# A change to a kernel

A Trainium2 kernel in Tile. Each change is traced through the code before it is run; then its result is given, and at the end why.

## The inputs

From the reference program:

~~~python
D_MODEL = 2048
BATCH = 1
SEQ = 512
DEPTH = 1
MEM_LEN = 256
DA_HEADS = 4
DA_HEAD_DIM = 128
DA_V_DIM = 2 * DA_HEAD_DIM
RET_HEADS = 4
RET_QK_DIM = 128
RET_V_DIM = 256
MIX_WIDTH = DA_HEADS * DA_V_DIM + RET_HEADS * RET_V_DIM
COL_SIZES = (
    DA_HEADS * 2 * DA_HEAD_DIM,
    DA_HEADS * 2 * DA_HEAD_DIM,
    DA_HEADS * DA_V_DIM,
    RET_HEADS * RET_QK_DIM,
    RET_HEADS * RET_QK_DIM,
    RET_HEADS * RET_V_DIM,
    RET_HEADS * RET_V_DIM,
)
IN_COLS = sum(COL_SIZES)
XATTN_HEADS = 4
XATTN_HEAD_DIM = D_MODEL // XATTN_HEADS
D_FF = ((8 * D_MODEL + 3 * 256 - 1) // (3 * 256)) * 256
BLOCK = 128
CHUNK = 128
NORM_EPS = 1e-6
NEG_INF = -1e30
kernel_name = "hybrid_diffattn_retention_block"
_drawn_inputs = setup_inputs
def setup_inputs(seed: int = 0) -> dict:
    key = jax.random.key(seed)
    ks = jax.random.split(key, 24)
    f32 = jnp.float32
    def w(k, shape, fan_in):
        return jax.random.normal(k, shape, f32) * fan_in ** -0.5
    def gain(k, shape):
        return 1.0 + 0.02 * jax.random.normal(k, shape, f32)
    return {
        "x": jax.random.normal(ks[0], (BATCH, SEQ, D_MODEL), f32),
        "mem": jax.random.normal(ks[1], (BATCH, MEM_LEN, D_MODEL), f32),
        "norm_mix_g": gain(ks[2], (DEPTH, D_MODEL)),
        "w_in": w(ks[3], (DEPTH, D_MODEL, IN_COLS), D_MODEL),
        "lambda_q1": 0.1 * jax.random.normal(ks[4], (DEPTH, DA_HEAD_DIM), f32),
        "lambda_k1": 0.1 * jax.random.normal(ks[5], (DEPTH, DA_HEAD_DIM), f32),
        "lambda_q2": 0.1 * jax.random.normal(ks[6], (DEPTH, DA_HEAD_DIM), f32),
        "lambda_k2": 0.1 * jax.random.normal(ks[7], (DEPTH, DA_HEAD_DIM), f32),
        "da_subln_g": gain(ks[8], (DEPTH, DA_V_DIM)),
        "w_o": w(ks[9], (DEPTH, MIX_WIDTH, D_MODEL), MIX_WIDTH),
        "norm_x_g": gain(ks[10], (DEPTH, D_MODEL)),
        "norm_mem_g": gain(ks[11], (DEPTH, D_MODEL)),
        "w_xq": w(ks[12], (DEPTH, D_MODEL, D_MODEL), D_MODEL),
        "w_xk": w(ks[13], (DEPTH, D_MODEL, D_MODEL), D_MODEL),
        "w_xv": w(ks[14], (DEPTH, D_MODEL, D_MODEL), D_MODEL),
        "w_xo": w(ks[15], (DEPTH, D_MODEL, D_MODEL), D_MODEL),
        "norm_ffn_g": gain(ks[16], (DEPTH, D_MODEL)),
        "w_gate": w(ks[17], (DEPTH, D_MODEL, D_FF), D_MODEL),
        "w_up": w(ks[18], (DEPTH, D_MODEL, D_FF), D_MODEL),
        "w_down": w(ks[19], (DEPTH, D_FF, D_MODEL), D_FF),
        "norm_f_g": gain(ks[20], (D_MODEL,)),
    }
def setup_inputs(seed=0):
    import zlib
    import numpy as np
    out = dict(_drawn_inputs(seed))
    spreads = {}
    factors = {'lambda_q1': 6.996,
     'da_subln_g': 5.815,
     'norm_x_g': 8.0,
     'norm_mem_g': 8.0,
     'norm_ffn_g': 4.615,
     'norm_f_g': 2.872}
    for name, (base, spread) in spreads.items():
        noise = np.random.default_rng([zlib.crc32(name.encode()), seed]).standard_normal(out[name].shape)
        drawn = base * np.exp(spread * noise) if base else spread * noise
        out[name] = __import__('jax').numpy.asarray(drawn.astype(out[name].dtype))
    for name, factor in factors.items():
        out[name] = (out[name] * factor).astype(out[name].dtype)
    return out
~~~

## The kernel

This version passes the check below.

~~~python
import math
from contextlib import ExitStack
import numpy as np
import concourse.bass as bass
import concourse.tile as tile
from concourse import mybir
from concourse.masks import make_identity
from concourse._compat import with_exitstack
F32 = mybir.dt.float32
F32R = mybir.dt.float32r
I32 = mybir.dt.int32
AF = mybir.ActivationFunctionType
ALU = mybir.AluOpType
AX = mybir.AxisListType
PSUM = bass.MemoryType.PSUM
DRAM = bass.MemoryType.DRAM
P = 128
D = 2048
KT = D // P
T = 512
NT = T // P
MEM = 256
MT = MEM // P
HEADS = 4
DFF = 5632
NB = DFF // 512
EPS = 1e-6
LAM_INIT = 0.8 - 0.6 * math.exp(-0.3 * 0)
C_DQ, C_DK, C_DV, C_RQ, C_RK, C_RV, C_RG = 0, 1024, 2048, 3072, 3584, 4096, 5120
SM = 128 ** -0.5
SX = 512 ** -0.5
LOADS_AHEAD = 5
SPLITS_AHEAD = 2
G_MIX, G_X, G_FFN, G_SUB, G_LAM = 0, 16, 32, 48, 50
NG = 54
def alibi_table():
    slopes = (2.0 ** (-8.0 * np.arange(1, HEADS + 1) / HEADS)).astype(np.float32)
    q = np.arange(P)[:, None]
    u = np.arange(T)[None, :]
    dist = q + (T - P) - u
    out = np.where(dist[None] >= 0, -slopes[:, None, None].astype(np.float64) * dist[None], -1e30)
    return (out / SM).astype(np.float32)
def decay_table():
    lg = np.log(1.0 - 2.0 ** (-5.0 - np.arange(HEADS))).astype(np.float32).astype(np.float64)
    j = np.arange(P)[:, None]
    t = np.arange(-P, T)[None, :]
    e = t - j
    out = np.where(e[None] >= 0, np.exp(lg[:, None, None] * np.maximum(e, 0)[None]), 0.0)
    return (out * SM).astype(np.float32)
@with_exitstack
def hybrid_block_kernel(ctx, tc, x, mem, norm_mix_g, w_in, lq1, lk1, lq2, lk2, subln_g, w_o, norm_x_g,
                        norm_mem_g, w_xq, w_xk, w_xv, w_xo, norm_ffn_g, w_gate, w_up, w_down, norm_f_g,
                        alibi, decay, out):
    nc = tc.nc
    x, mem, w_in, w_o = x[0], mem[0], w_in[0], w_o[0]
    w_xq, w_xk, w_xv, w_xo = w_xq[0], w_xk[0], w_xv[0], w_xo[0]
    w_gate, w_up, w_down, out = w_gate[0], w_up[0], w_down[0], out[0]
    ctx.enter_context(tc.manual_schedule())
    const = ctx.enter_context(tc.tile_pool(name="const", bufs=1))
    res = ctx.enter_context(tc.tile_pool(name="res", bufs=1))
    wp = ctx.enter_context(tc.tile_pool(name="wp", bufs=1))
    dram = ctx.enter_context(tc.tile_pool(name="dram", bufs=1, space=DRAM))
    ps_acc = ctx.enter_context(tc.tile_pool(name="ps_acc", bufs=4, space=PSUM))
    ps_aux = ctx.enter_context(tc.tile_pool(name="ps_aux", bufs=4, space=PSUM))
    def acc(name="acc"):
        return ps_acc.tile([P, 512], F32, tag="acc", name=name)
    def aux(name="aux"):
        return ps_aux.tile([P, 512], F32, tag="aux", name=name)
    phase = ExitStack()
    mp = phase.enter_context(tc.tile_pool(name="mp", bufs=1))
    ident = const.tile([P, P], F32, name="ident")
    make_identity(nc, ident)
    ones = const.tile([P, P], F32, name="ones")
    nc.vector.memset(ones, 1.0)
    gmrow = mp.tile([KT, P], F32, name="gmrow")
    nc.scalar.dma_start(out=gmrow, in_=norm_mem_g[0].rearrange("(k p) -> k p", p=P))
    grow = mp.tile([NG, P], F32, name="grow")
    for at, g in ((G_MIX, norm_mix_g), (G_X, norm_x_g), (G_FFN, norm_ffn_g)):
        nc.gpsimd.dma_start(out=grow[at:at + KT, :], in_=g[0].rearrange("(k p) -> k p", p=P))
    nc.gpsimd.dma_start(out=grow[G_SUB:G_SUB + 2, :], in_=subln_g[0].rearrange("(k p) -> k p", p=P))
    for n, v in enumerate((lq1, lk1, lq2, lk2)):
        nc.gpsimd.dma_start(out=grow[G_LAM + n:G_LAM + n + 1, :], in_=v)
    gm_ps = aux("gm_ps")
    nc.tensor.transpose(gm_ps[:, :KT], gmrow, ident[:KT, :KT])
    gm = const.tile([P, KT], F32, name="gm")
    nc.vector.tensor_copy(gm, gm_ps[:, :KT])
    gc = const.tile([P, NG], F32, name="gc")
    lam2 = const.tile([P, 2], F32, name="lam2")
    elam = const.tile([P, 2], F32, name="elam")
    lam = const.tile([P, 1], F32, name="lam")
    gsub = const.tile([P, 2], F32, name="gsub")
    def gains():
        g_ps = aux("g_ps")
        nc.tensor.transpose(g_ps[:, :NG], grow, ident[:NG, :NG])
        nc.vector.tensor_copy(gc, g_ps[:, :NG])
        for n in range(2):
            a = G_LAM + 2 * n
            nc.vector.tensor_tensor(out=lam2[:, n:n + 1], in0=gc[:, a:a + 1], in1=gc[:, a + 1:a + 2], op=ALU.mult)
        nc.vector.tensor_scalar(out=gsub, in0=gc[:, G_SUB:G_SUB + 2], scalar1=float(1.0 - LAM_INIT), scalar2=None,
                                op0=ALU.mult)
        yield
        l_ps = aux("l_ps")
        nc.tensor.matmul(l_ps[:, :2], ones, lam2, start=True, stop=True)
        nc.scalar.activation(elam, l_ps[:, :2], AF.Exp)
        nc.vector.scalar_tensor_tensor(out=lam, in0=elam[:, 0:1], scalar=float(LAM_INIT), in1=elam[:, 1:2],
                                       op0=ALU.add, op1=ALU.subtract)
    def tmp():
        return wp.tile([P, T], F32, tag="tmp", name="tmp", bufs=2)
    def split(hi, lo, src, scale=None):
        if scale is None:
            nc.scalar.copy(hi, src)
            nc.vector.tensor_tensor(out=lo, in0=src, in1=hi.bitcast(F32), op=ALU.subtract)
        else:
            nc.scalar.activation(hi, src, AF.Copy, scale=scale)
            nc.vector.scalar_tensor_tensor(out=lo, in0=src, scalar=scale, in1=hi.bitcast(F32),
                                           op0=ALU.mult, op1=ALU.subtract)
    def mm3(out_ap, lhs, rhs, first, last):
        (lh, ll), (rh, rl) = lhs, rhs
        nc.tensor.matmul(out_ap, lh, rh, start=first, stop=False)
        nc.tensor.matmul(out_ap, lh, rl, start=False, stop=False)
        nc.tensor.matmul(out_ap, ll, rh, start=False, stop=last)
    def rsqrt(dst, ss, n, pool):
        w = dst.shape[-1]
        v = pool.tile([P, w], F32, tag="rs_v", name="rs_v")
        nh = pool.tile([P, w], F32, tag="rs_h", name="rs_h")
        y = pool.tile([P, w], I32, tag="rs_y", name="rs_y")
        t = pool.tile([P, w], F32, tag="rs_t", name="rs_t")
        nc.vector.tensor_scalar(out=v, in0=ss, scalar1=1.0 / n, scalar2=EPS, op0=ALU.mult, op1=ALU.add)
        nc.vector.tensor_scalar(out=y, in0=v.bitcast(I32), scalar1=-0.5, scalar2=1597463007.0,
                                op0=ALU.mult, op1=ALU.add)
        nc.vector.tensor_scalar(out=nh, in0=v, scalar1=-0.5, scalar2=None, op0=ALU.mult)
        yf = y.bitcast(F32)
        for it in range(3):
            nc.vector.tensor_tensor(out=t, in0=yf, in1=yf, op=ALU.mult)
            nc.vector.tensor_tensor(out=t, in0=t, in1=nh, op=ALU.mult)
            nc.vector.scalar_tensor_tensor(out=dst if it == 2 else yf, in0=t, scalar=1.5, in1=yf,
                                           op0=ALU.add, op1=ALU.mult)
    def across(dst, cols, pool):
        b_ps = aux("b_ps")
        n = cols.shape[-1]
        for t in range(n):
            dg = pool.tile([P, P], F32, tag="diag", name="diag", bufs=2)
            nc.vector.tensor_scalar(out=dg, in0=ident, scalar1=cols[:, t:t + 1], scalar2=None, op0=ALU.mult)
            nc.tensor.matmul(b_ps[:, t * P:(t + 1) * P], ones, dg, start=True, stop=True)
        nc.vector.tensor_copy(dst, b_ps[:, :n * P])
    def token_sums(dst, sq):
        s_ps = aux("s_ps")
        n = dst.shape[-1]
        for t in range(n):
            nc.tensor.matmul(s_ps[:, t:t + 1], sq[:, t * P:(t + 1) * P], ones[:, 0:1], start=True, stop=True)
        nc.vector.tensor_copy(dst, s_ps[:, :n])
    plan = []
    raws, halves, side = {}, {}, []
    count = {"load": 0, "split": 0, "acc": 0}
    def load(i):
        raw = wp.tile([P, 1024], F32, tag="raw", name="raw", bufs=4)
        raws[i] = raw
        for view, src in plan[i]["src"](raw):
            nc.sync.dma_start(out=view, in_=src)
    def halve(i):
        raw = raws.pop(i)
        hi = wp.tile([P, 1024], F32R, tag="hi", name="hi", bufs=3)
        lo = wp.tile([P, 1024], F32R, tag="lo", name="lo", bufs=3)
        split(hi, lo, raw)
        halves[i] = (hi, lo)
    def step_side():
        for g in list(side):
            if next(g, "end") == "end":
                side.remove(g)
    def drain():
        while side:
            step_side()
    def load_more(upto):
        while count["load"] < min(upto, len(plan)):
            load(count["load"])
            count["load"] += 1
    def split_more(upto):
        while count["split"] < min(upto, len(plan)):
            halve(count["split"])
            count["split"] += 1
    def run_plan():
        for i, c in enumerate(plan):
            for f in c["early"]:
                f()
            load_more(i + LOADS_AHEAD)
            split_more(i + SPLITS_AHEAD)
            for f in c["before"]:
                f()
            c["use"](*halves.pop(i))
            if c["evac"] is not None:
                c["evac"]()
            step_side()
            if c["hook"] is not None:
                side.append(c["hook"]())
    def add(src, use, evac, hook):
        plan.append({"src": src, "use": use, "evac": evac, "hook": hook, "early": [], "before": []})
    def cols_chunk(w, k0, nk, *pieces):
        width = sum(n for _, n in pieces)
        def srcs(raw):
            v = raw.rearrange("p (k n) -> p k n", k=nk)
            at = 0
            for c0, n in pieces:
                yield v[:, :, at:at + n], w[k0:k0 + nk * P, c0:c0 + n].rearrange("(k p) n -> p k n", p=P)
                at += n
        assert nk * width == 1024
        return srcs
    def order(nk, nbanks, last):
        return [(a, b) for a in range(nbanks if last else nk) for b in range(nk if last else nbanks)]
    def feature_major(w, pieces, nk_total, rhs_of, n_moving, finish, hook=None, row0=0, bank=acc):
        width = sum(n for _, n in pieces)
        nk = 1024 // width
        nout = width // P
        banks = {}
        for k0 in range(0, nk_total, nk):
            last = k0 + nk >= nk_total
            def use(hi, lo, k0=k0, last=last):
                rhs = [rhs_of(k0 + kk) for kk in range(nk)]
                for a, b in order(nk, nout, last):
                    kk, o = (b, a) if last else (a, b)
                    if k0 == 0 and kk == 0:
                        banks[o] = bank(name="fm")
                    c = kk * width + o * P
                    mm3(banks[o][:, :n_moving], (hi[:, c:c + P], lo[:, c:c + P]), rhs[kk],
                        k0 + kk == 0, k0 + kk == nk_total - 1)
            add(cols_chunk(w, row0 + k0 * P, nk, *pieces), use,
                (lambda: [finish(o, banks[o]) for o in range(nout)]) if last else None, hook if last else None)
    def token_major(w, pieces, nk_total, lhs_of, ntok, finish, hook=None, row0=0):
        width = sum(n for _, n in pieces)
        nk = 1024 // width
        banks = {}
        for k0 in range(0, nk_total, nk):
            last = k0 + nk >= nk_total
            def use(hi, lo, k0=k0, last=last):
                for a, b in order(nk, ntok, last):
                    kk, t = (b, a) if last else (a, b)
                    if k0 == 0 and kk == 0:
                        banks[t] = acc(name="tm")
                    c = kk * width
                    mm3(banks[t][:, :width], lhs_of(k0 + kk, t), (hi[:, c:c + width], lo[:, c:c + width]),
                        k0 + kk == 0, k0 + kk == nk_total - 1)
            add(cols_chunk(w, row0 + k0 * P, nk, *pieces), use,
                (lambda: [finish(t, banks[t]) for t in range(ntok)]) if last else None, hook if last else None)
    xT = [res.tile([P, T], F32, name=f"xT{k}") for k in range(KT)]
    ah = [res.tile([P, T], F32R, name=f"ah{k}") for k in range(KT)]
    al = [res.tile([P, T], F32R, name=f"al{k}") for k in range(KT)]
    ssq = const.tile([P, T], F32, name="ssq")
    rx = const.tile([P, NT], F32, name="rx")
    xk_d = dram.tile([HEADS * P, 4 * MEM], F32, name="xk_d")
    h_d = dram.tile([HEADS * MEM, D], F32, name="h_d")
    def act_rhs(k):
        return ah[k], al[k]
    def act_lhs(k, t):
        return ah[k][:, t * P:(t + 1) * P], al[k][:, t * P:(t + 1) * P]
    mh = [mp.tile([P, MEM], F32R, name=f"mh{k}") for k in range(KT)]
    ml = [mp.tile([P, MEM], F32R, name=f"ml{k}") for k in range(KT)]
    ss_m = mp.tile([P, MT, 4], F32, name="ss_m")
    rm = mp.tile([P, MT], F32, name="rm")
    rm_bc = mp.tile([P, MEM], F32, name="rm_bc")
    def load_mem(g):
        for t in range(MT):
            nc.sync.dma_start(out=xT[MT * g + t], in_=mem[t * P:(t + 1) * P, g * 512:(g + 1) * 512])
    def turn_mem(k0):
        m_ps = aux("m_ps")
        for k2 in range(2):
            for t in range(MT):
                c = (k0 + k2) % 4 * P
                nc.tensor.transpose(m_ps[:, (k2 * MT + t) * P:(k2 * MT + t + 1) * P],
                                    xT[MT * (k0 // 4) + t][:, c:c + P], ident)
        for k2 in range(2):
            k = k0 + k2
            split(mh[k], ml[k], m_ps[:, k2 * MEM:(k2 + 1) * MEM], gm[:, k:k + 1])
    def start():
        load_mem(0)
        load_more(2)
        load_mem(1)
        load_more(4)
        load_mem(2)
        load_mem(3)
        turn_mem(0)
        split_more(1)
    def mem_stats():
        for g in range(4):
            for t in range(MT):
                junk = tmp()
                nc.scalar.activation(junk, xT[MT * g + t], AF.Square, accum_out=ss_m[:, t, g:g + 1])
            yield
        sm2 = mp.tile([P, MT], F32, name="sm2")
        nc.vector.tensor_reduce(out=sm2, in_=ss_m, op=ALU.add, axis=AX.X)
        rsqrt(rm, sm2, D, mp)
        yield
        across(rm_bc, rm, mp)
        yield
    def mem_rhs(k):
        return mh[k], ml[k]
    xv = {}
    def plan_memory(h):
        def fin_v(o, ps):
            if o == 0:
                xv[h] = (mp.tile([P, 4, MEM], F32R, tag="xvh", name="xvh", bufs=1),
                         mp.tile([P, 4, MEM], F32R, tag="xvl", name="xvl", bufs=1))
            split(xv[h][0][:, o, :], xv[h][1][:, o, :], ps[:, :MEM])
        def fin_k(o, ps):
            kst = mp.tile([P, MEM], F32, tag="kst", name="kst", bufs=2)
            nc.vector.tensor_tensor(out=kst, in0=ps[:, :MEM], in1=rm_bc, op=ALU.mult)
            nc.sync.dma_start(out=xk_d[h * P:(h + 1) * P, o * MEM:(o + 1) * MEM], in_=kst)
        feature_major(w_xv, [(h * 512, 512)], KT, mem_rhs, MEM, fin_v)
        feature_major(w_xk, [(h * 512, 512)], KT, mem_rhs, MEM, fin_k)
        for c0 in range(0, D, 512):
            def fin_h(t, ps, c0=c0):
                hst = mp.tile([P, 512], F32, tag="hst", name="hst", bufs=3)
                nc.scalar.activation(hst, ps, AF.Copy, scale=rm[:, t:t + 1])
                r0 = h * MEM + t * P
                nc.scalar.dma_start(out=h_d[r0:r0 + P, c0:c0 + 512], in_=hst)
            def lhs(k, t):
                return xv[h][0][:, k, t * P:(t + 1) * P], xv[h][1][:, k, t * P:(t + 1) * P]
            token_major(w_xo, [(c0, 512)], 4, lhs, MT, fin_h, row0=h * 512)
    ss_x = mp.tile([P, NT, 8], F32, name="ss_x")
    def prepare_x():
        yield from mem_stats()
        yield from gains()
        stages = {}
        def fetch(g):
            stages[g] = mp.tile([P, NT, 256], F32, tag="stage", name="x_st", bufs=2)
            nc.sync.dma_start(out=stages[g], in_=x[:, g * 256:(g + 1) * 256].rearrange("(t p) c -> p t c", p=P))
        fetch(0)
        yield
        yield
        for g in range(8):
            st = stages.pop(g)
            if g < 7:
                fetch(g + 1)
            banks = []
            for kk in range(2):
                t_ps = aux("xt_ps")
                for t in range(NT):
                    nc.tensor.transpose(t_ps[:, t * P:(t + 1) * P], st[:, t, kk * P:(kk + 1) * P], ident)
                banks.append(t_ps)
                yield
                nc.vector.tensor_copy(xT[g * 2 + kk], banks[kk])
            for t in range(NT):
                junk = tmp()
                nc.scalar.activation(junk[:, :256], st[:, t, :], AF.Square, accum_out=ss_x[:, t, g:g + 1])
                if t % 2:
                    yield
        sx4 = mp.tile([P, NT], F32, name="sx4")
        nc.vector.tensor_reduce(out=sx4, in_=ss_x, op=ALU.add, axis=AX.X)
        rsqrt(rx, sx4, D, mp)
        yield
        r_bc = mp.tile([P, T], F32, name="r_bc")
        across(r_bc, rx, mp)
        yield
        for k in range(KT):
            xn = tmp()
            nc.vector.tensor_tensor(out=xn, in0=xT[k], in1=r_bc, op=ALU.mult)
            yield
            split(ah[k], al[k], xn, gc[:, G_MIX + k:G_MIX + k + 1])
            yield
    live = {}
    pool = {}
    def half_pair(tag, shape, bufs=1):
        return (pool[0].tile(shape, F32R, tag=tag + "h", name=tag + "h", bufs=bufs),
                pool[0].tile(shape, F32R, tag=tag + "l", name=tag + "l", bufs=bufs))
    def sub(pair, *idx):
        return pair[0][idx], pair[1][idx]
    def plan_values(h):
        def fin_v(t, ps):
            if t == 0:
                live["v", h] = half_pair("v", [P, NT, 256])
            split(*sub(live["v", h], slice(None), t), ps[:, :256])
        def fin_vg(t, ps):
            fin_v(t, ps)
            if t == 0:
                live["g", h] = pool[0].tile([P, NT, 256], F32, tag="gate", name="gate", bufs=1)
            nc.scalar.activation(live["g", h][:, t, :], ps[:, 256:], AF.Silu)
        if h < 4:
            token_major(w_in, [(C_DV + h * 256, 256)], KT, act_lhs, NT, fin_v)
        else:
            r = h - 4
            token_major(w_in, [(C_RV + r * 256, 256), (C_RG + r * 256, 256)], KT, act_lhs, NT, fin_vg)
    def plan_qk(h):
        def fin_diff(o, ps):
            if o == 0:
                live["qk", h] = half_pair("qk", [P, 4, T])
            split(*sub(live["qk", h], slice(None), o), ps)
        if h < 4:
            feature_major(w_in, [(C_DQ + h * 256, 256), (C_DK + h * 256, 256)], KT, act_rhs, T, fin_diff,
                          hook=lambda: diff_head(h))
        else:
            r = h - 4
            feature_major(w_in, [(C_RQ + r * P, P), (C_RK + r * P, P)], KT, act_rhs, T, fin_diff,
                          hook=lambda: ret_head(h))
    def head_norm(om, ss):
        rs = pool[0].tile([P, NT], F32, tag="rs", name="rs", bufs=1)
        rsqrt(rs, ss, 256, pool[0])
        return rs
    def to_mixed(h, om, scale):
        mx = half_pair("mx", [P, 2, T])
        live["mx", h] = mx
        banks = []
        for e in range(2):
            t_ps = aux("mx_ps")
            for t in range(NT):
                nc.tensor.transpose(t_ps[:, t * P:(t + 1) * P], om[:, t, e * P:(e + 1) * P], ident)
            banks.append(t_ps)
        yield
        for e in range(2):
            split(mx[0][:, e, :], mx[1][:, e, :], banks[e], scale(e))
    def diff_head(h):
        qk = live["qk", h]
        tab = pool[0].tile([P, 640], F32, tag="tab", name="tab", bufs=1)
        nc.sync.dma_start(out=tab[:, :T], in_=alibi[h])
        om = pool[0].tile([P, NT, 256], F32, tag="om", name="om", bufs=1)
        ss = pool[0].tile([P, NT], F32, tag="ss", name="ss", bufs=1)
        stage = {}
        def scores(i):
            nk = max(256, (i + 1) * P)
            banks = []
            for c in range(2):
                s_ps = aux("s_ps")
                mm3(s_ps[:, :nk], sub(qk, slice(None), c, slice(i * P, (i + 1) * P)),
                    sub(qk, slice(None), 2 + c, slice(0, nk)), True, True)
                banks.append(s_ps)
            stage["s", i] = banks
        def exps(i):
            n = (i + 1) * P
            e = pool[0].tile([P, 2, (P, 2 * P, T, T)[i]], F32, tag=("e3", "e1", "gate", "e3")[i], name="e", bufs=1)
            st = pool[0].tile([P, 8], F32, tag="st", name="st", bufs=4)
            for c in range(2):
                nc.vector.tensor_tensor_reduce(out=e[:, c, :n], in0=stage["s", i][c][:, :n], in1=tab[:, T - n:T],
                                               op0=ALU.add, op1=ALU.max, scale=SM, scalar=-3e38,
                                               accum_out=st[:, c:c + 1])
            nc.vector.tensor_scalar(out=st[:, 2:4], in0=st[:, 0:2], scalar1=-1.0, scalar2=None, op0=ALU.mult)
            for c in range(2):
                nc.scalar.activation(e[:, c, :n], e[:, c, :n], AF.Exp, bias=st[:, 2 + c:3 + c],
                                     accum_out=st[:, 4 + c:5 + c])
            stage["e", i] = (e, st)
        def combine(i):
            n = (i + 1) * P
            e, st = stage["e", i]
            nc.vector.reciprocal(st[:, 6:8], st[:, 4:6])
            nc.vector.tensor_scalar(out=e[:, 1, :n], in0=e[:, 1, :n], scalar1=st[:, 7:8], scalar2=lam,
                                    op0=ALU.mult, op1=ALU.mult)
            nc.vector.scalar_tensor_tensor(out=e[:, 0, :n], in0=e[:, 0, :n], scalar=st[:, 6:7],
                                           in1=e[:, 1, :n], op0=ALU.mult, op1=ALU.subtract)
        def turn(i):
            e, _ = stage.pop(("e", i))
            t_ps = aux("at_ps")
            for j in range(i + 1):
                nc.tensor.transpose(t_ps[:, j * P:(j + 1) * P], e[:, 0, j * P:(j + 1) * P], ident)
            stage["t", i] = t_ps
        def halve_weights(i):
            n = (i + 1) * P
            stage["a", i] = half_pair("at" if i % 2 else "at0", [P, n])
            split(*stage["a", i], stage.pop(("t", i))[:, :n])
        def values(i):
            v, at = live["v", h], stage.pop(("a", i))
            o_ps = aux("o_ps")
            for j in range(i + 1):
                mm3(o_ps[:, :256], sub(at, slice(None), slice(j * P, (j + 1) * P)), sub(v, slice(None), j),
                    j == 0, j == i)
            stage["o", i] = o_ps
        def collect(i):
            o_ps = stage.pop(("o", i))
            nc.vector.tensor_copy(om[:, i, :], o_ps[:, :256])
            junk = tmp()[:, :256]
            nc.scalar.activation(junk, o_ps[:, :256], AF.Square, accum_out=ss[:, i:i + 1])
        steps = ((0, scores), (3, turn), (5, values), (1, exps), (2, combine), (4, halve_weights), (6, collect))
        for n in range(NT + 6):
            for late, f in steps:
                if 0 <= n - late < NT:
                    f(n - late)
            yield
        rs = head_norm(om, ss)
        for t in range(NT):
            nc.vector.tensor_scalar(out=om[:, t, :], in0=om[:, t, :], scalar1=rs[:, t:t + 1], scalar2=None,
                                    op0=ALU.mult)
        yield
        yield from to_mixed(h, om, lambda e: gsub[:, e:e + 1])
    def ret_head(h):
        qk = live["qk", h]
        tab = pool[0].tile([P, 640], F32, tag="tab", name="tab", bufs=1)
        nc.sync.dma_start(out=tab, in_=decay[h - 4])
        om = pool[0].tile([P, NT, 256], F32, tag="om", name="om", bufs=1)
        ss = pool[0].tile([P, NT], F32, tag="ss", name="ss", bufs=1)
        rts, all_banks, outs = [], [], []
        for p in range(2):
            nj = 2 * p + 2
            i0 = p * 256
            banks = []
            for j in range(nj):
                if j % 2 == 0:
                    banks.append(aux("rs_ps"))
                mm3(banks[-1][:, (j % 2) * 256:(j % 2 + 1) * 256], sub(qk, slice(None), 1, slice(j * P, (j + 1) * P)),
                    sub(qk, slice(None), 0, slice(i0, i0 + 256)), True, True)
            all_banks.append(banks)
        yield
        for p in range(2):
            nj = 2 * p + 2
            i0 = p * 256
            st = pool[0].tile([P, nj, 256], F32, tag=("e1", "e3")[p], name="rst", bufs=1)
            rt = half_pair("at" if p else "at0", [P, nj, 256])
            for j in range(nj):
                a = i0 - j * P + P
                nc.vector.tensor_tensor(out=st[:, j, :], in0=all_banks[p][j // 2][:, (j % 2) * 256:(j % 2 + 1) * 256],
                                        in1=tab[:, a:a + 256], op=ALU.mult)
            yield
            split(rt[0], rt[1], st)
            rts.append(rt)
            yield
        while ("g", h) not in live:
            yield
        yield
        v = live["v", h]
        for p in range(2):
            o_ps = aux("ro_ps")
            for ii in range(2):
                i = 2 * p + ii
                for j in range(i + 1):
                    mm3(o_ps[:, ii * 256:(ii + 1) * 256], sub(rts[p], slice(None), j, slice(ii * P, (ii + 1) * P)),
                        sub(v, slice(None), j), j == 0, j == i)
            outs.append(o_ps)
        yield
        for p in range(2):
            nc.vector.tensor_copy(om[:, 2 * p:2 * p + 2, :], outs[p].rearrange("p (i c) -> p i c", i=2))
            for ii in range(2):
                junk = tmp()[:, :256]
                nc.scalar.activation(junk, outs[p][:, ii * 256:(ii + 1) * 256], AF.Square,
                                     accum_out=ss[:, 2 * p + ii:2 * p + ii + 1])
        rs = head_norm(om, ss)
        gate = live["g", h]
        for t in range(NT):
            nc.vector.scalar_tensor_tensor(out=om[:, t, :], in0=om[:, t, :], scalar=rs[:, t:t + 1],
                                           in1=gate[:, t, :], op0=ALU.mult, op1=ALU.mult)
        yield
        yield from to_mixed(h, om, lambda e: None)
    def plan_wo(h, done=None):
        for c0 in range(0, D, 512):
            def fin(o, ps, c0=c0):
                k = c0 // P + o
                nc.vector.tensor_tensor(out=xT[k], in0=xT[k], in1=ps, op=ALU.add)
                if done is not None:
                    done(k)
            feature_major(w_o, [(c0, 512)], 2, lambda k: sub(live["mx", h], slice(None), k), T, fin, row0=h * 256)
    prep = {"done": KT, "ready": 0, "gen": None}
    def prepare(at):
        prep.update(done=0, ready=0)
        for k in range(KT):
            while prep["ready"] <= k:
                yield
            split(ah[k], al[k], xT[k], gc[:, at + k:at + k + 1])
            prep["done"] = k + 1
            square(k)
            if k % 2:
                yield
        yield
        st4 = wp.tile([P, NT], F32, tag="st4", name="st4", bufs=1)
        token_sums(st4, ssq)
        yield
        rsqrt(rx, st4, D, wp)
    def square(k):
        if k == 0:
            nc.scalar.activation(ssq, xT[k], AF.Square)
        else:
            sq = tmp()
            nc.scalar.activation(sq, xT[k], AF.Square)
            nc.vector.tensor_tensor(out=ssq, in0=ssq, in1=sq, op=ALU.add)
    def start_prepare(at):
        prep["gen"] = prepare(at)
        side.append(prep["gen"])
        next(prep["gen"])
    def prepared_rhs(k):
        while prep["done"] <= k:
            next(prep["gen"])
        return ah[k], al[k]
    marks = []
    def plan_xq(h):
        def fin(o, ps):
            if o == 0:
                live["xq"] = half_pair("xq", [P, 4, T])
            split(*sub(live["xq"], slice(None), o), ps)
        def fetch():
            live["raw"] = pool[0].tile([P, 4, MEM], F32, tag="xe", name="xkr", bufs=1)
            nc.sync.dma_start(out=live["raw"].rearrange("p o m -> p (o m)"), in_=xk_d[h * P:(h + 1) * P, :])
        def halve_keys():
            live["xk"] = half_pair("xk", [P, 4, MEM])
            split(*live["xk"], live["raw"])
        feature_major(w_xq, [(h * 512, 512)], KT, prepared_rhs, T, fin, hook=lambda: cross_head(h))
        marks.append((len(plan) - 3, fetch))
        marks.append((len(plan) - 1, halve_keys))
    def cross_head(h):
        xk = live["xk"]
        xq = live["xq"]
        banks = []
        for i in range(NT):
            if i % 2 == 0:
                banks.append(aux("xs_ps"))
            for d in range(4):
                mm3(banks[-1][:, (i % 2) * MEM:(i % 2 + 1) * MEM], sub(xq, slice(None), d, slice(i * P, (i + 1) * P)),
                    sub(xk, slice(None), d), d == 0, d == 3)
        yield
        sc = pool[0].tile([P, 5, NT], F32, tag="xst", name="xst", bufs=1)
        nc.vector.tensor_scalar(out=sc[:, 0, :], in0=rx, scalar1=float(SX), scalar2=None, op0=ALU.mult)
        e = pool[0].tile([P, NT, MEM], F32, tag="xe", name="xe", bufs=1)
        for b in range(2):
            nc.vector.tensor_reduce(out=sc[:, 1, 2 * b:2 * b + 2], in_=banks[b].rearrange("p (i m) -> p i m", i=2),
                                    op=ALU.max, axis=AX.X)
        nc.vector.scalar_tensor_tensor(out=sc[:, 2, :], in0=sc[:, 1, :], scalar=-1.0, in1=sc[:, 0, :],
                                       op0=ALU.mult, op1=ALU.mult)
        for i in range(NT):
            nc.scalar.activation(e[:, i, :], banks[i // 2][:, (i % 2) * MEM:(i % 2 + 1) * MEM], AF.Exp,
                                 scale=sc[:, 0, i:i + 1], bias=sc[:, 2, i:i + 1], accum_out=sc[:, 3, i:i + 1])
        yield
        nc.vector.reciprocal(sc[:, 4, :], sc[:, 3, :])
        for i in range(NT):
            nc.vector.tensor_scalar(out=e[:, i, :], in0=e[:, i, :], scalar1=sc[:, 4, i:i + 1], scalar2=None,
                                    op0=ALU.mult)
        banks = []
        for m in range(MT):
            t_ps = aux("xt_ps")
            for i in range(NT):
                nc.tensor.transpose(t_ps[:, i * P:(i + 1) * P], e[:, i, m * P:(m + 1) * P], ident)
            banks.append(t_ps)
        yield
        pt = live["pt"]
        for m in range(MT):
            split(*sub(pt, slice(None), h * MT + m), banks[m])
        live["pt_done"] = h
    def pt_rhs(k):
        while live["pt_done"] < k // MT:
            step_side()
        return sub(live["pt"], slice(None), k)
    def plan_xo():
        for c0 in range(0, D, 512):
            def fin(o, ps, c0=c0):
                k = c0 // P + o
                nc.vector.tensor_tensor(out=xT[k], in0=xT[k], in1=ps, op=ALU.add)
                prep["ready"] = k + 1
            feature_major(h_d, [(c0, 512)], HEADS * MT, pt_rhs, T, fin)
    turns = [0]
    def alternate():
        turns[0] += 1
        return (acc, aux)[turns[0] % 2 == 0]
    def plan_gate(b):
        def fin(o, ps):
            t = tmp()
            nc.vector.tensor_tensor(out=t, in0=ps, in1=live["r_bc"], op=ALU.mult)
            s = pool[0].tile([P, T], F32, tag=f"gs{o}", name="gs", bufs=1)
            nc.scalar.activation(s, t, AF.Silu)
            nc.vector.tensor_tensor(out=s, in0=s, in1=live["r_bc"], op=ALU.mult)
            live["s", o] = s
        feature_major(w_gate, [(b * 512, 512)], KT, prepared_rhs, T, fin, bank=alternate())
    def plan_up(b):
        def fin(o, ps):
            if o == 0:
                live["a"] = half_pair("a", [P, 4, T])
            s = live["s", o]
            nc.vector.tensor_tensor(out=s, in0=ps, in1=s, op=ALU.mult)
            split(*sub(live["a"], slice(None), o), s)
        feature_major(w_up, [(b * 512, 512)], KT, prepared_rhs, T, fin, bank=alternate())
    def plan_down(b):
        for c0 in range(0, D, 512):
            def fin(o, ps, c0=c0):
                k = c0 // P + o
                nc.vector.tensor_tensor(out=xT[k], in0=xT[k], in1=ps, op=ALU.add)
                prep["ready"] = k + 1
            feature_major(w_down, [(c0, 512)], 4, lambda k: sub(live["a"], slice(None), k), T, fin, row0=b * 512,
                          bank=alternate())
    def last_weights():
        raw = {}
        def fetch(j):
            raw[j] = wp.tile([P, 1024], F32, tag="raw", name="raw", bufs=4)
            r0, c0 = (NB - 1) * 512 + j % 2 * 256, j // 2 * 512
            nc.sync.dma_start(out=raw[j].rearrange("p (k n) -> p k n", k=2),
                              in_=w_down[r0:r0 + 256, c0:c0 + 512].rearrange("(k p) n -> p k n", p=P))
        fetch(0)
        fetch(1)
        yield
        for j in range(KT // 2):
            for kk in range(2):
                split(ah[2 * j + kk], al[2 * j + kk], raw[j][:, kk * 512:(kk + 1) * 512])
            if j + 2 < KT // 2:
                fetch(j + 2)
            yield
    def turn_residual():
        live["y"] = [pool[0].tile([P, D], F32, name=f"y{t}") for t in range(NT)]
        for k0 in range(0, KT, 4):
            for t in range(NT):
                t_ps = acc("y_ps")
                for k in range(4):
                    nc.tensor.transpose(t_ps[:, k * P:(k + 1) * P], xT[k0 + k][:, t * P:(t + 1) * P], ident)
                nc.vector.tensor_copy(live["y"][t][:, k0 * P:k0 * P + 512], t_ps)
                if t % 2:
                    yield
        for c in range(4):
            nc.gpsimd.dma_start(out=xT[c], in_=norm_f_g[c * 512:(c + 1) * 512].partition_broadcast(P))
    def finish():
        a = live["a"]
        for t in range(NT):
            y = live["y"][t]
            ss = wp.tile([P, 4], F32, tag="yss", name="yss", bufs=2)
            banks = [(aux if t % 2 else acc)("y") for c in range(4)]
            for u, v in order(4, 4, t > 0):
                k, c = (v, u) if t else (u, v)
                w = 4 * c + k
                mm3(banks[c], (a[0][:, k, t * P:(t + 1) * P], a[1][:, k, t * P:(t + 1) * P]), (ah[w], al[w]),
                    k == 0, k == 3)
            for c in range(4):
                yc = y[:, c * 512:(c + 1) * 512]
                nc.vector.tensor_tensor(out=yc, in0=yc, in1=banks[c], op=ALU.add)
                sq = tmp()
                nc.scalar.activation(sq, yc, AF.Square, accum_out=ss[:, c:c + 1])
                nc.vector.tensor_tensor(out=yc, in0=yc, in1=xT[c], op=ALU.mult)
            s1 = wp.tile([P, 1], F32, tag="ys1", name="ys1", bufs=2)
            nc.vector.tensor_reduce(out=s1, in_=ss, op=ALU.add, axis=AX.X)
            rsqrt(rx[:, t:t + 1], s1, D, wp)
            for c in range(4):
                yc = y[:, c * 512:(c + 1) * 512]
                if c % 2:
                    nc.scalar.activation(yc, yc, AF.Copy, scale=rx[:, t:t + 1])
                else:
                    nc.vector.tensor_scalar(out=yc, in0=yc, scalar1=rx[:, t:t + 1], scalar2=None, op0=ALU.mult)
                nc.sync.dma_start(out=out[t * P:(t + 1) * P, c * 512:(c + 1) * 512], in_=yc)
    def new_phase(name):
        def begin():
            phase.close()
            pool[0] = phase.enter_context(tc.tile_pool(name=name, bufs=1))
        return begin
    def before(f):
        marks.append((len(plan), f))
    for h in range(HEADS):
        plan_memory(h)
    before(drain)
    before(new_phase("mix"))
    for h in range(8):
        plan_qk(h)
        plan_values(h)
        if h >= 1:
            plan_wo(h - 1)
    before(drain)
    before(lambda: start_prepare(G_X))
    plan_wo(7, lambda k: prep.update(ready=k + 1))
    before(new_phase("cross"))
    def begin_cross():
        live["pt"] = half_pair("pt", [P, HEADS * MT, T])
        live["pt_done"] = -1
    before(begin_cross)
    for h in range(HEADS):
        plan_xq(h)
    before(lambda: start_prepare(G_FFN))
    plan_xo()
    def begin_ffn():
        live["r_bc"] = pool[0].tile([P, T], F32, name="r_bc")
    def spread():
        while prep["gen"] in side:
            step_side()
        across(live["r_bc"], rx, wp)
    before(new_phase("ffn"))
    before(begin_ffn)
    plan_gate(0)
    marks.append((len(plan) - 1, spread))
    plan_up(0)
    for b in range(1, NB):
        plan_gate(b)
        plan_down(b - 1)
        plan_up(b)
    marks.append((len(plan) - 9, lambda: side.append(last_weights())))
    marks.append((len(plan) - 8, lambda: side.append(turn_residual())))
    for i, f in marks:
        plan[i]["before"].append(f)
    for n in range(1, KT // 2):
        plan[n - 1]["early"].append(lambda n=n: turn_mem(2 * n))
    plan[KT // 2]["early"].append(lambda: side.append(prepare_x()))
    start()
    run_plan()
    drain()
    finish()
    phase.close()
_INS = ['x', 'mem', 'norm_mix_g', 'w_in', 'lambda_q1', 'lambda_k1', 'lambda_q2', 'lambda_k2', 'da_subln_g', 'w_o',
        'norm_x_g', 'norm_mem_g', 'w_xq', 'w_xk', 'w_xv', 'w_xo', 'norm_ffn_g', 'w_gate', 'w_up', 'w_down',
        'norm_f_g']
_OUTS = [((1, T, D), 'float32')]
def kernel(**inputs):
    import concourse.bacc as _bacc
    from concourse.bass_utils import run_bass_kernel_spmd as _run
    nc = _bacc.Bacc("TRN2", target_bir_lowering=False, num_devices=1)
    arrays, args = {}, []
    given = {name: np.ascontiguousarray(inputs[name]) for name in _INS}
    given["alibi"] = alibi_table()
    given["decay"] = decay_table()
    for name, a in given.items():
        arrays[f"in_{name}_dram"] = a
        args.append(nc.dram_tensor(f"in_{name}_dram", a.shape, mybir.dt.from_np(a.dtype), kind="ExternalInput").ap())
    for i, (shape, dtype) in enumerate(_OUTS):
        dt = mybir.dt.from_np(np.dtype(dtype))
        args.append(nc.dram_tensor(f"out_{i}_dram", shape, dt, kind="ExternalOutput").ap())
    with tile.TileContext(nc) as tc:
        hybrid_block_kernel(tc, *args)
    r = _run(nc, [arrays], core_ids=[0])
    got = tuple(r.results[0][f"out_{i}_dram"] for i in range(len(_OUTS)))
    return got[0]
~~~

## The check

Each version is built for the chip and then run in the instruction-level simulator with its race detector on. The run must end, and the outputs must be finite and agree with the reference within bounds. A version can fail by a data race, a semaphore race, a deadlock, NaN or inf, wrong values, a read of memory that it has not written, or a refusal by the build. The simulator fills memory that was never written with NaN and refuses most reads of bytes that still belong to an earlier tile. Tile gives a tile its slot at its first write; tiles of one tag take their slots in the order in which the code first writes them, while other ready work may be reordered; a deadlock over slots is found when the kernel is built. The race detector takes semaphore waits and drains, with what follows from them, as order. Queue order serves between TensorE's matmuls and transposes, except in the row-tile case below; on another engine it does not order a compute instruction's write after an earlier compute instruction's read, whatever the distance. It also counts as data races, when nothing orders them, two engines on one PSUM bank and 32-partition quadrant, reads included; two matmuls from different row tiles of one tiling mode into one bank and quadrant; and two Pool instructions in which different Q7 cores both read or both write the same 16 partitions, the cores being counted from each operand's start partition. A wait on an engine's compute instruction covers its earlier compute instructions. Most reads of SBUF or PSUM bytes last written under another tensor's name are refused, padding included.

## Change 1, to the kernel above

~~~diff
--- before.py
+++ after.py
@@ -29,8 +29,8 @@
 C_DQ, C_DK, C_DV, C_RQ, C_RK, C_RV, C_RG = 0, 1024, 2048, 3072, 3584, 4096, 5120
 SM = 128 ** -0.5
 SX = 512 ** -0.5
-LOADS_AHEAD = 5
-SPLITS_AHEAD = 2
+LOADS_AHEAD = 6
+SPLITS_AHEAD = 3
 G_MIX, G_X, G_FFN, G_SUB, G_LAM = 0, 16, 32, 48, 50
 NG = 54
 def alibi_table():
@@ -135,13 +135,17 @@
             nc.vector.tensor_tensor(out=t, in0=t, in1=nh, op=ALU.mult)
             nc.vector.scalar_tensor_tensor(out=dst if it == 2 else yf, in0=t, scalar=1.5, in1=yf,
                                            op0=ALU.add, op1=ALU.mult)
-    def across(dst, cols, pool):
+    def across(dst, cols):
+        n = cols.shape[-1]
+        dg = tmp()
+        for t in range(n):
+            nc.vector.tensor_scalar(out=dg[:, t * P:(t + 1) * P], in0=ident, scalar1=cols[:, t:t + 1], scalar2=None,
+                                    op0=ALU.mult)
+        yield
         b_ps = aux("b_ps")
-        n = cols.shape[-1]
         for t in range(n):
-            dg = pool.tile([P, P], F32, tag="diag", name="diag", bufs=2)
-            nc.vector.tensor_scalar(out=dg, in0=ident, scalar1=cols[:, t:t + 1], scalar2=None, op0=ALU.mult)
-            nc.tensor.matmul(b_ps[:, t * P:(t + 1) * P], ones, dg, start=True, stop=True)
+            nc.tensor.matmul(b_ps[:, t * P:(t + 1) * P], ones, dg[:, t * P:(t + 1) * P], start=True, stop=True)
+        yield
         nc.vector.tensor_copy(dst, b_ps[:, :n * P])
     def token_sums(dst, sq):
         s_ps = aux("s_ps")
@@ -189,11 +193,12 @@
             c["use"](*halves.pop(i))
             if c["evac"] is not None:
                 c["evac"]()
-            step_side()
+            if c["side"]:
+                step_side()
             if c["hook"] is not None:
                 side.append(c["hook"]())
     def add(src, use, evac, hook):
-        plan.append({"src": src, "use": use, "evac": evac, "hook": hook, "early": [], "before": []})
+        plan.append({"src": src, "use": use, "evac": evac, "hook": hook, "early": [], "before": [], "side": True})
     def cols_chunk(w, k0, nk, *pieces):
         width = sum(n for _, n in pieces)
         def srcs(raw):
@@ -288,7 +293,7 @@
         nc.vector.tensor_reduce(out=sm2, in_=ss_m, op=ALU.add, axis=AX.X)
         rsqrt(rm, sm2, D, mp)
         yield
-        across(rm_bc, rm, mp)
+        yield from across(rm_bc, rm)
         yield
     def mem_rhs(k):
         return mh[k], ml[k]
@@ -300,7 +305,7 @@
                          mp.tile([P, 4, MEM], F32R, tag="xvl", name="xvl", bufs=1))
             split(xv[h][0][:, o, :], xv[h][1][:, o, :], ps[:, :MEM])
         def fin_k(o, ps):
-            kst = mp.tile([P, MEM], F32, tag="kst", name="kst", bufs=2)
+            kst = mp.tile([P, MEM], F32, tag="kst", name="kst", bufs=4)
             nc.vector.tensor_tensor(out=kst, in0=ps[:, :MEM], in1=rm_bc, op=ALU.mult)
             nc.sync.dma_start(out=xk_d[h * P:(h + 1) * P, o * MEM:(o + 1) * MEM], in_=kst)
         feature_major(w_xv, [(h * 512, 512)], KT, mem_rhs, MEM, fin_v)
@@ -347,7 +352,7 @@
         rsqrt(rx, sx4, D, mp)
         yield
         r_bc = mp.tile([P, T], F32, name="r_bc")
-        across(r_bc, rx, mp)
+        yield from across(r_bc, rx)
         yield
         for k in range(KT):
             xn = tmp()
@@ -461,7 +466,7 @@
             stage["o", i] = o_ps
         def collect(i):
             o_ps = stage.pop(("o", i))
-            nc.vector.tensor_copy(om[:, i, :], o_ps[:, :256])
+            nc.scalar.copy(om[:, i, :], o_ps[:, :256])
             junk = tmp()[:, :256]
             nc.scalar.activation(junk, o_ps[:, :256], AF.Square, accum_out=ss[:, i:i + 1])
         steps = ((0, scores), (3, turn), (5, values), (1, exps), (2, combine), (4, halve_weights), (6, collect))
@@ -521,7 +526,7 @@
             outs.append(o_ps)
         yield
         for p in range(2):
-            nc.vector.tensor_copy(om[:, 2 * p:2 * p + 2, :], outs[p].rearrange("p (i c) -> p i c", i=2))
+            nc.scalar.copy(om[:, 2 * p:2 * p + 2, :], outs[p].rearrange("p (i c) -> p i c", i=2))
             for ii in range(2):
                 junk = tmp()[:, :256]
                 nc.scalar.activation(junk, outs[p][:, ii * 256:(ii + 1) * 256], AF.Square,
@@ -684,13 +689,15 @@
     def turn_residual():
         live["y"] = [pool[0].tile([P, D], F32, name=f"y{t}") for t in range(NT)]
         for k0 in range(0, KT, 4):
+            banks = []
             for t in range(NT):
                 t_ps = acc("y_ps")
                 for k in range(4):
                     nc.tensor.transpose(t_ps[:, k * P:(k + 1) * P], xT[k0 + k][:, t * P:(t + 1) * P], ident)
-                nc.vector.tensor_copy(live["y"][t][:, k0 * P:k0 * P + 512], t_ps)
-                if t % 2:
-                    yield
+                banks.append(t_ps)
+            yield
+            for t in range(NT):
+                nc.vector.tensor_copy(live["y"][t][:, k0 * P:k0 * P + 512], banks[t])
         for c in range(4):
             nc.gpsimd.dma_start(out=xT[c], in_=norm_f_g[c * 512:(c + 1) * 512].partition_broadcast(P))
     def finish():
@@ -704,22 +711,23 @@
                 w = 4 * c + k
                 mm3(banks[c], (a[0][:, k, t * P:(t + 1) * P], a[1][:, k, t * P:(t + 1) * P]), (ah[w], al[w]),
                     k == 0, k == 3)
+            gained = [xT[4 + (4 * t + c) % 12] for c in range(4)]
             for c in range(4):
                 yc = y[:, c * 512:(c + 1) * 512]
                 nc.vector.tensor_tensor(out=yc, in0=yc, in1=banks[c], op=ALU.add)
                 sq = tmp()
                 nc.scalar.activation(sq, yc, AF.Square, accum_out=ss[:, c:c + 1])
-                nc.vector.tensor_tensor(out=yc, in0=yc, in1=xT[c], op=ALU.mult)
+                nc.vector.tensor_tensor(out=gained[c], in0=yc, in1=xT[c], op=ALU.mult)
             s1 = wp.tile([P, 1], F32, tag="ys1", name="ys1", bufs=2)
             nc.vector.tensor_reduce(out=s1, in_=ss, op=ALU.add, axis=AX.X)
             rsqrt(rx[:, t:t + 1], s1, D, wp)
             for c in range(4):
-                yc = y[:, c * 512:(c + 1) * 512]
                 if c % 2:
-                    nc.scalar.activation(yc, yc, AF.Copy, scale=rx[:, t:t + 1])
+                    nc.scalar.activation(gained[c], gained[c], AF.Copy, scale=rx[:, t:t + 1])
                 else:
-                    nc.vector.tensor_scalar(out=yc, in0=yc, scalar1=rx[:, t:t + 1], scalar2=None, op0=ALU.mult)
-                nc.sync.dma_start(out=out[t * P:(t + 1) * P, c * 512:(c + 1) * 512], in_=yc)
+                    nc.vector.tensor_scalar(out=gained[c], in0=gained[c], scalar1=rx[:, t:t + 1], scalar2=None,
+                                            op0=ALU.mult)
+                nc.sync.dma_start(out=out[t * P:(t + 1) * P, c * 512:(c + 1) * 512], in_=gained[c])
     def new_phase(name):
         def begin():
             phase.close()
@@ -736,6 +744,9 @@
         plan_values(h)
         if h >= 1:
             plan_wo(h - 1)
+            if h < 7:
+                for c in plan[-4:]:
+                    c["side"] = False
     before(drain)
     before(lambda: start_prepare(G_X))
     plan_wo(7, lambda k: prep.update(ready=k + 1))
@@ -753,18 +764,18 @@
     def spread():
         while prep["gen"] in side:
             step_side()
-        across(live["r_bc"], rx, wp)
+        side.append(across(live["r_bc"], rx))
     before(new_phase("ffn"))
     before(begin_ffn)
     plan_gate(0)
-    marks.append((len(plan) - 1, spread))
+    marks.append((len(plan) - 5, spread))
     plan_up(0)
     for b in range(1, NB):
         plan_gate(b)
         plan_down(b - 1)
         plan_up(b)
     marks.append((len(plan) - 9, lambda: side.append(last_weights())))
-    marks.append((len(plan) - 8, lambda: side.append(turn_residual())))
+    marks.append((len(plan) - 8, lambda: side.insert(0, turn_residual())))
     for i, f in marks:
         plan[i]["before"].append(f)
     for n in range(1, KT // 2):
~~~

### Trace

1. The diff, hunk by hunk.
- LOADS_AHEAD goes 5 to 6 and SPLITS_AHEAD 2 to 3 (tags `raw` 4 slots, `hi`/`lo` 3 slots).
- `across` becomes a generator with two inner yields. Its diagonals move from tag `diag` to one `tmp` tile, and it keeps `b_ps` in tag `aux`.
- `run_plan` calls `step_side()` only when `c["side"]` is set.
- `prepare_x` and its memory part use `yield from across(...)` for `rm_bc` and `r_bc`.
- `kst` goes from 2 to 4 slots.
- Two PSUM evacuations in the heads move from VectorE to ScalarE.
- `turn_residual` holds four `acc` banks per group, one yield per group.
- `finish` writes scaled rows into `gained`, taken from `xT[4..15]`.
- The `plan_wo(h - 1)` chunks skip the side step for h = 1..6.
- `spread` appends the generator, three chunks or more before its reader; `turn_residual` is put first in `side`.

2. Look-ahead at the start. `start()` leaves loads 0..3 and split 0. At i = 0, `load_more(6)` issues loads 4 and 5, then `split_more(3)` issues splits 1 and 2. Load 4 takes raw 0's slot. Load 5 needs raw 1's slot, released by split 1, which is later in the code. Is that a cycle? Split 1 runs on ScalarE and VectorE; it needs raw 1, loaded earlier on the sync queue, and a fresh `hi`/`lo` slot. Load 5 waits for it and nothing that split 1 needs stands behind load 5. No cycle.

3. Look-ahead in the middle. At trip i, load i+5 reuses the slot of raw i+1, split on trip i-1. Split i+2 takes the `hi` slot of chunk i-1, whose matmuls are on trip i-1. Three pairs are live: i, i+1, i+2, which equals the three slots. This closes.

4. Look-ahead at the end, L chunks. On trip L-9 the raws L-6, L-5, L-4 are live; `last_weights` fetches f0 and f1. The sync order from there is f0, f1, L-3, f2, L-2, f3, L-1, f4. With four slots, f1 waits for split L-6 (trip L-8), L-3 for f0's split (trip L-8), f2 for split L-5 (trip L-7), L-2 for f1's split (trip L-7), L-1 for f2's split (trip L-6). Each split needs only raws ahead of the waiter on the queue. No cycle here either.

5. The generator `across` for `rm_bc`. Who writes `rm_bc` before its first reader? The reader is `fin_k`: `nc.vector.tensor_tensor(out=kst, in0=ps[:, :MEM], in1=rm_bc, op=ALU.mult)`. In `plan_memory(0)` the width is 512, so nk = 2 and KT = 16 gives 8 chunks for `w_xv` (plan 0..7) and 8 for `w_xk` (plan 8..15). `fin_k` is the evac of plan 15. The side generator is appended by `plan[KT // 2]["early"]`, that is on trip 8, and advances once at the end of each trip:
- trips 8, 9, 10, 11: `mem_stats` squares for g = 0, 1, 2, 3, each ending at a yield;
- trip 12: `tensor_reduce`, `rsqrt(rm, ...)`, yield;
- trip 13: `across` writes the two diagonals into `dg`, first new yield;
- trip 14: the two matmuls into `b_ps`, second new yield;
- trip 15: `nc.vector.tensor_copy(dst, b_ps[:, :n * P])`, the only write of `rm_bc`.

6. Order inside trip 15. `run_plan` does `c["use"]`, then `if c["evac"] is not None: c["evac"]()`, then `step_side()`. So the four `fin_k` calls of head 0 are traced before the copy of trip 15. Could another call advance the side list earlier? The `drain` mark sits at the start of the mix phase, far later; `spread`, `pt_rhs` and `prepared_rhs` belong to later phases; no chunk in 0..15 has a hook. All `side` flags here are True, so the count stands. Before the change the whole of `across` ran on trip 13, two trips ahead of the reader.

7. Consequence. `rm_bc` is a one-slot tile of pool `mp` with no write before the read. Dependencies follow the traced access order, so the read has no producer and the later copy counts as a write after a read. The first `kst` multiply, for o = 0, takes bytes never written under that name. No reordering repairs this, because the copy is ordered behind the read. Heads 1 to 3 read after trip 15 and would be served.

8. The other `across` users. In `prepare_x`, `r_bc` is read by the following `xn` multiply in the same generator, after `yield from` finishes. In `spread`, the mark at len-5 is the fourth of eight gate chunks: diagonals on that trip, matmuls on the fifth, copy on the sixth; the gate evac is on the eighth. Both are written first. The `tmp` tile `dg` is 512 wide, enough for n = 4, and only written columns are read.

9. Skipped side steps. `diff_head(h)` needs 13 advances. It gets 4 in `plan_values(h)`, 8 in `plan_qk(h+1)` and 4 in `plan_values(h+1)`, 16 in all, before `plan_wo(h)` reads `live["mx", h]`. Enough for these heads.

10. ScalarE copies read PSUM and write SBUF `om` in fp32, a legal pair according to the Trainium skill's PSUM page.

11. `turn_residual` on trips L-8 onwards takes four `acc` banks; `alternate()` gives the last `plan_up` the `aux` banks, and down(9)'s last banks were evacuated on trip L-9. Copies follow one trip later. In `finish`, t = 0 uses `xT[4..7]`, t = 1 `xT[8..11]`, t = 2 `xT[12..15]`, t = 3 `xT[4..7]` again, behind the tracked output DMA of t = 0; gains stay in `xT[0..3]`. Sound.

12. Weighing. The one fault found is certain on every schedule: `fin_k` of head 0 on trip 15 reads `rm_bc` before its only write. It should be met as a read of memory never written; a build-time complaint or a NaN is a lesser form of the same fault. The forecast is a failure by that read.

Verdict before the run: it reads memory that it has not written, or goes out of bounds (chance of passing: 3 in 100).

### Result

The version read memory that it had not written, or went out of bounds.

~~~text
RuntimeError: Attempt to read data for sbuf tensor rm_bc_190 (id: 100) accessed memory that's uninitialized
~~~

## Trying a fix

Steps 5 to 7 found this: `rm_bc_190` in the message is the tile `rm_bc`, read by `fin_k` on trip 15 ahead of its only write. The id 100 adds nothing. Appending `prepare_x` on trip 7 supplies the missing advance while keeping both new yields.

~~~diff
--- before.py
+++ after.py
@@ -781,5 +781,5 @@
     for n in range(1, KT // 2):
         plan[n - 1]["early"].append(lambda n=n: turn_mem(2 * n))
-    plan[KT // 2]["early"].append(lambda: side.append(prepare_x()))
+    plan[KT // 2 - 1]["early"].append(lambda: side.append(prepare_x()))
     start()
     run_plan()
~~~

The eighth advance, which copies `b_ps` into `rm_bc`, now ends trip 14, before the evacuation on trip 15. The memory transposes end on trip 6, so squaring from trip 7 meets loaded data, and `xT` is overwritten only later. The first fault could have hidden one in the tail or in the overlapping heads 3 and 4. Chance of passing: 88 in 100.

The patched version passed the check.

The run confirms that the build and the simulator accept the copy one trip ahead of the evacuation on trip 15; the patched version was not run on a chip. The patch cures the order of write and read and keeps every part of change 1. It gives up only the later start of `prepare_x`, on trip 8. Exhausting `across(rm_bc, rm)` within one advance would also serve, losing the spread of that call.

## Why change 1 failed

The deciding rule is the check's: no read of memory that the version has not written. Tile takes its dependencies from the traced accesses in the code's order, so a write traced later cannot hold the read back. Before the change, the undivided `across` protected these lines. A chip would be harmed (not run): head 0's keys would be scaled by leftover SBUF bytes, stored to `xk_d` and used in cross attention.

The trace in hindsight. The forecast was right. Step 5 decided it by counting the advances, and step 6 by putting the evacuation ahead of `step_side()`. One detail of step 9 is false: for h = 3 the next head is a retention head, so `plan_qk(4)` gives 4 advances and `plan_values(4)` gives 8, not 8 and 4; the total is still 16. The patched version keeps the deeper look-ahead, the `tmp` diagonals, the skipped side steps and the `gained` rows, so the simulator accepts what steps 2 to 4 and 8 to 11 closed; it settles nothing about the chip. Step 9 did not count `ret_head`; that pass covers it in the simulator.

To carry over. When a helper becomes a generator advanced once per trip, recount the trip on which its last write is traced against the first reader's trip, including whether evacuation or the side step comes first within a trip.
